# A change to a kernel

A Trainium2 kernel in raw Bass. Each change is traced through the code before it is run; then its result is given, and at the end why.

## The inputs

From the reference program:

~~~python
D_MODEL = 1024
BATCH = 1
SEQ = 256
DEPTH = 2
GRID_W = 64
CTX_LEN = 256
HEAD_DIM = 64
NORM_EPS = 1e-6
POOL_WIDTH = D_MODEL // 4
POOL_WINDOWS = (2, 4, 8, 16)
POOL_GROUP = POOL_WIDTH // 4
GLA_WIDTH = D_MODEL // 4
GLA_DK = 64
GLA_DV = 64
GLA_HEADS = GLA_WIDTH // GLA_DV
GLA_GATE_RANK = 16
GLA_GATE_NORM = 16.0
GLA_CHUNK = 64
ATTN_WIDTH = D_MODEL // 2
ATTN_Q_HEADS = ATTN_WIDTH // HEAD_DIM
ATTN_KV_HEADS = ATTN_Q_HEADS // 4
ATTN_KV_WIDTH = ATTN_KV_HEADS * HEAD_DIM
Q_BLOCK = 128
ROPE_THETA = 10000.0
MLP_HIDDEN = 4 * D_MODEL
IN_SIZES = (POOL_WIDTH,
            GLA_HEADS * GLA_DK, GLA_HEADS * GLA_DK,
            GLA_WIDTH, GLA_WIDTH,
            GLA_GATE_RANK, GLA_GATE_RANK,
            ATTN_WIDTH, ATTN_KV_WIDTH, ATTN_KV_WIDTH)
IN_WIDTH = sum(IN_SIZES)
MIX_WIDTH = POOL_WIDTH + GLA_WIDTH + ATTN_WIDTH
N_MIXERS = 2
RMS_EPS = 1e-6
L2_EPS = 1e-6
GDN_HEADS = 8
GDN_DK = 128
GDN_DV = 128
GDN_CONV = 4
GDN_CHUNK = 64
N_DIL_GROUPS = 3
def setup_inputs(seed=0):
    out = dict(first_inputs(seed))
    for name, value in second_inputs(seed + 1).items():
        if name != "x":
            out[name + "_2"] = value
    return out
def setup_inputs(seed=0):
    import zlib
    import numpy as np
    out = dict(_drawn_inputs(seed))
    spreads = {}
    factors = {'g_mix': 2.881,
     'b_gate': 7.24,
     'g_gla': 7.588,
     'g_q': 8.0,
     'g_k': 8.0,
     'norm_mix_2': 4.828,
     'norm_ffn_2': 5.134,
     'gdn_norm_w_2': 8.0,
     'dil_q_norm_2': 23.267,
     'dil_k_norm_2': 21.939}
    for name, (base, spread) in spreads.items():
        noise = np.random.default_rng([zlib.crc32(name.encode()), seed]).standard_normal(out[name].shape)
        drawn = base * np.exp(spread * noise) if base else spread * noise
        out[name] = __import__('jax').numpy.asarray(drawn.astype(out[name].dtype))
    for name, factor in factors.items():
        out[name] = (out[name] * factor).astype(out[name].dtype)
    return out
~~~

## The kernel

This version passes the check below. Parts that the changes do not touch are left out, as marked.

~~~python
from contextlib import ExitStack
import numpy as np
import concourse.bass as bass
from concourse import mybir
F32 = mybir.dt.float32
F32R = mybir.dt.float32r
U8 = mybir.dt.uint8
ALU = mybir.AluOpType
ACT = mybir.ActivationFunctionType
AX = mybir.AxisListType
D = 1024
UW = 2080
# ... lines 13 to 31 left out
    def then_inc(self, signal, *keys):
        by = signal.up(keys)
        if self.ins is not None:
            self.ins.then_inc(signal.sem, by)
class Engine:
    def __init__(self):
        self.eng, self.held, self.j, self.cap, self.squared = None, {}, 0, 10 ** 9, None
    def begin(self, eng):
        self.eng, self.held, self.j, self.cap, self.squared = eng, {}, 0, 10 ** 9, None
    def wait_ge(self, signal, key):
        if self.eng is None:
            return
        v = signal.at[key]
        if self.held.get(signal, 0) < v:
            self.held[signal] = v
            self.eng.wait_ge(signal.sem, v)
    def matmul(self, o, l, r, start, stop):
        return Made(None if self.eng is None else self.eng.matmul(o, l, r, start=start, stop=stop))
# ... lines 50 to 53 left out
    def transpose(self, o, i, idn):
        return Made(None if self.eng is None else self.eng.transpose(o, i, idn))
    def act(self, o, i, f, **k):
        return Made(None if self.eng is None else self.eng.activation(o, i, f, **k))
    def copy(self, o, i):
        return Made(None if self.eng is None else self.eng.tensor_copy(o, i))
    def tt(self, o, a, b, op):
        return Made(None if self.eng is None else self.eng.tensor_tensor(o, a, b, op))
    def ts(self, o, a, s1, s2, op0, op1=None):
        if self.eng is None:
            return Made(None)
        if s2 is None:
            return Made(self.eng.tensor_scalar(o, a, s1, None, op0))
        return Made(self.eng.tensor_scalar(o, a, s1, s2, op0, op1))
    def stt(self, o, a, s, b, op0, op1):
        return Made(None if self.eng is None else self.eng.scalar_tensor_tensor(o, a, s, b, op0, op1))
    def reduce(self, o, i, op, **k):
        return Made(None if self.eng is None else self.eng.tensor_reduce(o, i, AX.X, op, **k))
# ... lines 72 to 75 left out
    def memset(self, o, v):
        return Made(None if self.eng is None else self.eng.memset(o, v))
    def dma(self, o, i):
        return Made(None if self.eng is None else self.eng.dma_start(o, i))
# ... lines 80 to 83 left out
        self.banks, self.n = banks, 0
# ... lines 85 to 89 left out
        self.aps, self.bank, self.before, self.had = aps, {}, {}, {}
# ... lines 91 to 95 left out
    def of(self, key):
        return self.aps[self.bank[key]]
class Tile:
    def __init__(self, i, j, name, idx, k0, nk, c0, n):
        self.i, self.j, self.name, self.idx, self.k0, self.nk, self.c0, self.n = i, j, name, idx, k0, nk, c0, n
    def of(self, ap):
        return ap[:, 0:self.nk * self.n].rearrange("p (k n) -> p k n", k=self.nk)
def weave(*streams):
    live = [[0.0, 1.0 / n, g] for g, n in streams]
    while live:
        x = min(live, key=lambda y: y[0])
        x[0] += x[1]
        if next(x[2], live) is live:
            live = [y for y in live if y is not x]
# ... lines 110 to 119 left out
def program(nc, T, out):
    ctx = ExitStack()
    with ctx:
# ... lines 123 to 136 left out
        CF = sb("CF", 2304)
# ... lines 138 to 147 left out
        R8 = sb("R8", 1536)
        SM = sb("SM", 1744)
        KZ = sb("KZ", 1024)
        banks = Banks([ctx.enter_context(nc.psum_tensor(f"ps{i}", [128, 512], F32))[:, :] for i in range(8)])
# ... lines 152 to 154 left out
        def cf(i, n=128):
            return CF[:, 128 * i:128 * i + n]
        IDN, TRIF, TRIB, SSUF, SPRE, ONE16, MSKT, MSKN = [cf(i) for i in range(8)]
        LM = CF[:, 1024:1920].rearrange("p (l n) -> p l n", l=7)
        ROPE = CF[:, 1920:2048].rearrange("p (t c r i) -> p t c r i", t=2, c=2, r=2)
        at = [0]
        def small(n):
            a = at[0]
            at[0] += n
            assert at[0] <= 1744
            return SM[:, a:a + n]
        NH = small(32)
# ... lines 167 to 173 stand in the diff
        GGLA = small(128).rearrange("p (l d) -> p l d", l=2)
        GNW = small(128)
        DQK = small(128).rearrange("p (a d) -> p a d", a=2)
        ALD = small(16)
        WP = small(256).rearrange("p (l a d) -> p l a d", l=2, a=2)
        ecol = small(8)
        HM = small(2)
        s_pj = [small(8) for _ in range(4)]
        s_at = [small(24) for _ in range(2)]
        s_tn = [small(2) for _ in range(4)]
        s_gl = [small(4) for _ in range(4)]
        s_l2 = [small(16) for _ in range(2)]
        s_dg = small(16)
        s_go = [small(4) for _ in range(4)]
# ... lines 188 to 203 stand in the diff
        pe_gemm = signal("gemm")
        act_mod, pe_mod, dve_mod = signal("mod_row"), signal("mod_turn"), signal("mod_col")
        act_tn, pool_tn, dve_tn, pe_tn = [signal(n) for n in ("norm_act", "norm_rstd", "norm_dve", "norm_turn")]
        act_pj, pool_pj, dve_pj, pe_pj = [signal(n) for n in ("feat_act", "feat_pool", "feat_dve", "feat_turn")]
# ... lines 208 to 225 left out
        tiles, split_tiles, tile_of = [], [], {}
        def use(name, idx, k0, nk, c0, n, split=True):
            key = (name, idx, k0, c0)
            if key not in tile_of:
# ... lines 230 to 237 left out
                tile_of[key] = t
            return tile_of[key]
        def load_weights():
            for t in tiles:
# ... lines 242 to 248 left out
                sp.dma(t.of(t.raw), src).then_inc(w_land[t.i % NRAW], t.i)
# ... lines 250 to 252 left out
        def act_splits(upto):
            while act.j <= min(upto, act.cap, len(split_tiles) - 1):
                t = split_tiles[act.j]
                for h, a, b in halves_of(t):
# ... lines 257 to 259 left out
                    act.act(t.hi[:, a:b], t.raw[:, a:b], ACT.Copy).then_inc(act_w, ("hi", t.i, h))
# ... lines 261 to 292 left out
        def act_rows(key, ws, tls, evac=None):
            for c, w in enumerate(ws):
                for ti in tls:
                    if ti == tls[0]:
                        act_splits(tile_of[w[0], w[1], w[2], w[4]].j + 1)
# ... lines 298 to 300 left out
        def dve_rows(key, ws, tls, evac=None):
            for c, w in enumerate(ws):
                for ti in tls:
                    if ti == tls[0]:
                        dve_splits(tile_of[w[0], w[1], w[2], w[4]].j + 1)
# ... lines 306 to 319 left out
        def pe_modulate(m):
            l, ch = chunks[m]
            b = banks.take(("mod", m), ring)
            wait_free(("mod", m))
            for k0 in (0, 4):
                t = use("w_mod", l, k0, 4, 512 * ch, 512, False)
# ... lines 326 to 347 stand in the diff
            dve.wait_ge(pe_mod, ("turn", m))
            b = banks.of(("modt", m))
            dve.copy(MODC[:, l, :, ch // 2, 4 * (ch % 2):4 * (ch % 2) + 4], b[:, 0:8].rearrange("p (k s) -> p s k", s=2)).then_inc(
                dve_mod, ("free", ("modt", m)), ("col", m))
# ... lines 352 to 355 left out
        def dve_modend(l, c0, c1):
            js = slice(c0 // 2, c1 // 2)
            dve.wait_ge(dve_mod, ("col", 12 * l + c1 - 1))
            dve.wait_ge(dve_c, "cols")
            for sq in range(2):
                dve.tt(MODC[:, l, sq, js], MODC[:, l, sq, js], BMv[:, l, js], ALU.add).then_inc(dve_mod, ("bias", l, c1))
            dve.wait_ge(dve_mod, ("bias", l, c1))
            for j in range(2):
                if c0 <= 6 * j + 2 < c1:
                    for sq in range(2):
                        dve.stt(GS[:, l, sq, j, :], MODC[:, l, sq, 3 * j + 1, :], 1.0, VCv[:, j, l, :], ALU.add, ALU.mult).then_inc(
                            dve_mod, ("gain", l, j))
        def pe_mods(ms):
            for m in ms:
                pe_modulate(m)
                yield
                pe_modturn(m)
                yield
        def act_mods(ms):
            for m in ms:
                act_modulate(m)
                yield
                yield
        def dve_mods(ms):
            for m in ms:
# ... lines 381 to 388 stand in the diff
            return GS[:, l, ti // 2, j, :], MODC[:, l, ti // 2, 3 * j, :], ("gain", l, j)
        def block(t, ti):
            wide = t in ("in0", "mlp0", "in1", "mlp1")
# ... lines 392 to 400 left out
        def pool_rstd(t, ti):
            s = s_tn[ti]
            pool.wait_ge(act_tn, ("sq", t, ti, 1))
            pool.tt(s[:, 0:1], s[:, 0:1], s[:, 1:2], ALU.add).then_inc(pool_tn, ("sum", t, ti))
            pool.wait_ge(pool_tn, ("sum", t, ti))
            pool.ts(s[:, 0:1], s[:, 0:1], 1.0 / D, EPS, ALU.mult, ALU.add).then_inc(pool_tn, ("mean", t, ti))
            pool.wait_ge(pool_tn, ("mean", t, ti))
            pool.tt(s[:, 0:1], s[:, 0:1], NH[:, 0:1], ALU.pow).then_inc(pool_tn, ("rstd", t, ti))
        def dve_norm(t, ti, had=None, row=None):
            dve.wait_ge(pool_tn, ("rstd", t, ti))
            if had is not None:
                dve.wait_ge(pe_tn, ("turn", t, had, 1))
                if row is None:
                    dve.wait_ge(dve_tn, ("lo", t, had, 1))
            xb, s = XNb[ti % 2], s_tn[ti][:, 0:1]
            if row is None:
                dve.ts(xb, XRt[:, ti, :], s, None, ALU.mult).then_inc(dve_tn, ("xn", t, ti))
            else:
                dve.stt(xb, XRt[:, ti, :], s, row, ALU.mult, ALU.mult).then_inc(dve_tn, ("xn", t, ti))
        def pe_norm(t, ti):
            xb = XNb[ti % 2]
            for h in range(2):
# ... lines 423 to 426 left out
                for i in range(4):
                    k = 4 * h + i
                    m = pe.transpose(b[:, 128 * i:128 * i + 128], xb[:, 128 * k:128 * k + 128], IDN)
                m.then_inc(pe_tn, ("turn", t, ti, h))
        def act_turned(t, ti, modulated):
            hi, _, cs = block(t, ti)
            xb = XNb[ti % 2]
            for h in range(2):
                ks = slice(4 * h, 4 * h + 4)
                b = banks.of(("tn", t, ti, h))
                act.wait_ge(pe_tn, ("turn", t, ti, h))
                if not modulated:
                    act.act(hi[:, ks, cs], h4(b), ACT.Copy).then_inc(act_tn, ("hi", t, ti, h))
# ... lines 440 to 450 left out
                act.act(hi[:, ks, cs], h4(xb[:, 512 * h:512 * h + 512]), ACT.Copy).then_inc(act_tn, ("hi", t, ti, h))
        def dve_turned(t, ti, modulated):
            hi, lo, cs = block(t, ti)
            xb = XNb[ti % 2]
            if modulated:
                g, sh, done = gain_of(t, ti)
                b = banks.of(("tn", t, ti, 1))
                dve.wait_ge(pe_tn, ("turn", t, ti, 1))
# ... lines 459 to 481 left out
        def small_loads():
# ... lines 483 to 493 left out
            yield DQK[:, 0, :], T["dil_q_norm_2"][0, :].partition_broadcast(128)
            yield DQK[:, 1, :], T["dil_k_norm_2"][0, :].partition_broadcast(128)
            yield ALD[:, 0:8], T["gdn_a_log_2"][0, :].partition_broadcast(128)
            yield ALD[:, 8:16], T["gdn_dt_bias_2"][0, :].partition_broadcast(128)
        def sp_start():
            sp.dma(CROW[0:1, :], T["c_ctx"].rearrange("(a n) -> a n", a=1)).then_inc(ld_c, "c_ctx")
            sp.dma(CROW[1:2, :], T["c"]).then_inc(ld_c, "c")
            sp.dma(CF[:, 0:128], T["cf"][:, 0:128]).then_inc(ld_id, "idn")
        def pe_start():
            b = banks.take("crow", ring)
            pe.wait_ge(act_c, "silu")
            pe.wait_ge(ld_id, "idn")
            for k in range(8):
                m = pe.transpose(b[:, 2 * k:2 * k + 2], CROW[:, 128 * k:128 * k + 128], IDN[0:2, 0:2])
            m.then_inc(pe_c, "crow")
            pe.wait_ge(dve_c, "sc")
# ... lines 510 to 516 left out
            pe.wait_ge(ld_small, "all")
            pe.transpose(b[:, 0:68], vr[0:68, :], IDN[0:68, 0:68])
            pe.transpose(b[:, 128:224], v_ap[0:96, 1, :], IDN[0:96, 0:96])
            pe.transpose(b[:, 256:352], CWR, IDN[0:96, 0:96]).then_inc(pe_c, "cols")
            for ti in range(4):
                pe_norm("in0", ti)
        def act_start():
            act.dma(XRt[:, 2:4, :], T["x"][0].rearrange("(t p) d -> p t d", p=128)).then_inc(ld_x, "x")
            act.dma(XRt[:, 0:2, :], T["ctx"][0].rearrange("(t p) d -> p t d", p=128)).then_inc(ld_ctx, "ctx")
            act.wait_ge(ld_c, "c")
            act.act(CROW, CROW, ACT.Silu).then_inc(act_c, "silu")
            for o, i in small_loads():
                m = act.dma(o, i)
                m.then_inc(ld_small, "all")
            for ti in range(4):
                act.wait_ge(*((ld_ctx, "ctx") if ti < 2 else (ld_x, "x")))
                for c in range(2):
# ... lines 534 to 540 stand in the diff
            for ti in range(4):
                act_turned("in0", ti, True)
            act_splits(1)
# ... lines 544 to 551 stand in the diff
                dve_modturn(m)
            b = banks.of("cols")
            dve.wait_ge(pe_c, "cols")
            dve.copy(VC, b[:, 0:68])
            dve.copy(BMC, b[:, 128:224])
            dve.copy(CWC, b[:, 256:352]).then_inc(dve_c, ("free", "cols"), "cols")
            dve_modend(0, 0, 4)
            for ti in range(4):
                dve_turned("in0", ti, True)
                if ti < 2:
# ... lines 562 to 570 stand in the diff
            pool.memset(KZ[:, :], 0.0).then_inc(pool_c, "kz")
            pool.wait_ge(dve_c, "wz")
            for l in range(2):
                for d in range(2):
                    pool.dma(WG[16 * d:16 * d + 16, l, 256 * d:256 * d + 256], T["w_gate"][l, d]).then_inc(ld_wg, "all")
                    pool.dma(WG[32:33, l, 256 * d:256 * d + 256], T["b_gate"][l, d:d + 1, :]).then_inc(ld_wg, "all")
# ... lines 577 to 601 left out
        COLS = {"akv": (1824, 256), "aq": (1312, 512), "gr": (1024, 288), "pq": (0, 512), "kv": (512, 512)}
        NAMES = ("akv", "aq", "gr", "pq", "kv")
        def tls_of(name, l):
            return UPD[l] if name in ("aq", "pq") else ALLT
        def proj_spec(name, l):
            return spec("w_in", l, 0, 8, *COLS[name])
        PSTEPS = [[(n, c, ti) for n in NAMES for c in range(2) for ti in tls_of(n, l)] for l in range(2)]
        TURNED = [(l, n, ti) for l in range(2) for n in NAMES for ti in tls_of(n, l) if n != "kv" or ti in UPD[l]]
# ... lines 610 to 627 left out
        def pe_feature(l, n, ti):
# ... lines 629 to 632 left out
            if n in ("akv", "aq"):
                pe.wait_ge(dve_pj, ("row", l, n, ti))
                for a in range(1 if n == "akv" else 4):
                    m = pe.transpose(b[:, 128 * a:128 * a + 128], st[:, 128 * a:128 * a + 128], IDN)
            elif n == "gr":
                pe.wait_ge(act_pj, ("row", l, n, ti))
                m = pe.transpose(b[0:32, 0:128], st[:, 0:32], IDN)
            else:
                pe.wait_ge(act_pj if n == "pq" else dve_pj, ("row", l, n, ti))
                for a in range(2):
                    m = pe.transpose(b[:, 128 * a:128 * a + 128], st[:, 128 * a:128 * a + 128], IDN)
            m.then_inc(pe_pj, ("turn", l, n, ti))
# ... lines 645 to 650 left out
                        act_splits(tile_of["w_in", l, 4 * c, COLS[n][0]].j + 1)
# ... lines 652 to 656 left out
        def act_given(l, n, ti):
            ps = banks.of(((n, l), ti))
            act.wait_ge(pe_gemm, ("acc", (n, l), ti))
            if n in ("akv", "aq", "gr", "pq"):
                st, had, s = st_of(l, n, ti)
                if had:
                    act.wait_ge(pe_pj, ("turn", *had))
# ... lines 664 to 666 left out
            elif n == "gr":
                m = act.act(st[:, 0:32], ps[:, 256:288], ACT.Copy)
                if ti in UPD[l]:
                    m.then_inc(act_pj, ("row", l, n, ti))
                    act.act(UG[:, ti, :], ps[:, 0:256], ACT.Silu).then_inc(act_pj, ("free", ((n, l), ti)), ("silu", l, ti))
                else:
                    m.then_inc(act_pj, ("free", ((n, l), ti)), ("row", l, n, ti))
            elif n == "pq":
                act.act(PU[:, ti, :], ps[:, 0:256], ACT.Copy).then_inc(act_pj, ("p", l, ti))
                act.act(st[:, 0:256], ps[:, 256:512], ACT.Copy).then_inc(act_pj, ("free", ((n, l), ti)), ("row", l, n, ti))
        def act_feature(l, n, ti):
# ... lines 678 to 682 left out
            act.wait_ge(pe_pj, ("turn", l, n, ti))
# ... lines 684 to 688 left out
            elif n == "aq":
                act.act(QT[:, :, cs], h4(b), ACT.Copy, scale=0.125).then_inc(act_pj, free, ("qt", l, ti))
            else:
                to, scale, what = (GQT, 0.125, "gq") if n == "pq" else (GKT, 1.0, "gk")
                act.act(to[:, :, cs], b[:, 0:256].rearrange("p (a t) -> p a t", a=2), ACT.Copy, scale=scale).then_inc(
                    act_pj, free, (what, l, ti))
        def pool_project(l):
            steps = PSTEPS[l]
            for s in range(len(steps) + LAG):
                if s < len(steps) and steps[s][1] == 1:
                    n, c, ti = steps[s]
                    if n in ("akv", "aq"):
# ... lines 701 to 703 left out
                        pool.ts(sv, sv, 1.0 / 64, EPS, ALU.mult, ALU.add).then_inc(pool_pj, ("mean", l, n, ti))
                        pool.wait_ge(pool_pj, ("mean", l, n, ti))
                        pool.tt(sv, sv, NH[:, 0:nh], ALU.pow).then_inc(pool_pj, ("rstd", l, n, ti))
                    elif n == "gr" and ti in UPD[l]:
                        pool.wait_ge(act_pj, ("silu", l, ti))
                        pool.wait_ge(ld_small, "all")
# ... lines 710 to 712 left out
        def dve_project(l):
            steps = PSTEPS[l]
            for s in range(len(steps) + LAG):
# ... lines 716 to 718 left out
                        dve_splits(tile_of["w_in", l, 4 * c, COLS[n][0]].j + 1)
# ... lines 720 to 724 left out
                if r := given(steps, s - LAG):
                    if r[0] == "gr":
                        b = banks.of(("f", l, "gr", r[2]))
                        dve.wait_ge(pe_pj, ("turn", l, "gr", r[2]))
                        dve.copy(RT[0:32, 128 * r[2]:128 * r[2] + 128], b[0:32, 0:128]).then_inc(
                            dve_pj, ("free", ("f", l, "gr", r[2])), ("rt", l, r[2]))
                yield
        def dve_given(l, n, ti):
            ps = banks.of(((n, l), ti))
            if n in ("akv", "aq"):
# ... lines 735 to 737 left out
                if n == "akv":
                    dve.copy(UA[:, ti, :], ps[:, 128:256]).then_inc(dve_pj, ("av", l, ti))
                dve.reduce(s[:, 0:nh], st[:, 0:64 * nh].rearrange("p (h d) -> p h d", h=nh), ALU.add).then_inc(dve_pj, ("sum", l, n, ti))
            elif n == "kv":
# ... lines 742 to 744 left out
                if ti < 2:
                    if ti in UPD[l]:
                        dve.copy(UK[:, ti, :], ps[:, 0:256])
                    else:
                        dve.copy(UK[:, ti, :], ps[:, 0:256]).then_inc(dve_pj, free, ("gv", l, ti))
                if ti in UPD[l]:
                    st, had, _ = st_of(l, n, ti)
                    if had:
                        dve.wait_ge(pe_pj, ("turn", *had))
                    dve.copy(st[:, 0:256], ps[:, 0:256]).then_inc(dve_pj, free, ("gv", l, ti), ("row", l, n, ti))
        def dve_qk(l, n, ti):
# ... lines 756 to 772 left out
            dve.wait_ge(ld_small, "all")
            m = dve.tt(v, v, mid(GQK[:, l, 0 if n == "aq" else 1, :], nh), ALU.mult)
            if ti < 2:
                m.then_inc(dve_pj, ("row", *k))
# ... lines 777 to 781 left out
            dve.wait_ge(ld_cf, "cf")
# ... lines 783 to 791 left out
            dve.tt(x4[:, :, :, 1, :], x4[:, :, :, 1, :], s4[:, :, :, 1, :], ALU.add).then_inc(dve_pj, ("row", *k))
        UNITS = [[(sq, qt, h) for sq in SEQS[l] for qt in range(2) for h in range(8)] for l in range(2)]
        def pe_attention(l):
# ... lines 795 to 834 left out
        def act_attention(l):
            units = UNITS[l]
            for step in range(len(units) + 3):
                if step < len(units):
                    sq, qt, h = units[step]
                    nk, ti = 2 + 2 * sq, 2 * sq + qt
                    s = s_at[ti % 2]
                    act.wait_ge(dve_at, ("mx", l, step))
                    if step >= 4:
                        act.wait_ge(pe_at, ("pt", l, step - 4))
                    act.act(PBb[step % 4][:, 0:128 * nk], banks.of(("s", l, step))[:, 0:128 * nk], ACT.Exp, bias=s[:, h:h + 1],
                            accum_out=s[:, 8 + h:9 + h]).then_inc(act_at, ("free", ("s", l, step)), ("e", l, step))
                yield
                u = step - 2
                if 0 <= u < len(units) and u % 2 == 0:
                    n = 128 * (2 + 2 * units[u][0])
                    act.wait_ge(pe_at, ("pt", l, u))
                    if u >= 2:
                        act.wait_ge(pe_at, ("o", l, u - 2))
                    act.act(PTb[0][:, 0:n], banks.of(("pt", l, u))[:, 0:n], ACT.Copy).then_inc(act_at, ("free", ("pt", l, u)), ("p", l, u))
                yield
                yield
        def dve_attention(l):
            units = UNITS[l]
            for step in range(len(units) + 3):
                if step < len(units):
                    sq, qt, h = units[step]
                    nk, ti = 2 + 2 * sq, 2 * sq + qt
                    dve.wait_ge(pe_at, ("s", l, step))
                    dve.reduce(s_at[ti % 2][:, h:h + 1], banks.of(("s", l, step))[:, 0:128 * nk], ALU.max, negate=True).then_inc(
                        dve_at, ("mx", l, step))
                yield
                u = step - 2
                if 0 <= u < len(units) and u % 2:
                    n = 128 * (2 + 2 * units[u][0])
                    dve.wait_ge(pe_at, ("pt", l, u))
                    if u >= 2:
                        dve.wait_ge(pe_at, ("o", l, u - 2))
                    dve.copy(PTb[1][:, 0:n], banks.of(("pt", l, u))[:, 0:n]).then_inc(dve_at, ("free", ("pt", l, u)), ("p", l, u))
                yield
                u = step - 3
                if 0 <= u < len(units) and units[u][2] == 7:
                    sq, qt, h = units[u]
                    ti = 2 * sq + qt
                    s = s_at[ti % 2]
                    dve.wait_ge(act_at, ("e", l, u))
                    dve.reciprocal(s[:, 16:24], s[:, 8:16]).then_inc(dve_at, ("rc", l, ti))
                    dve.wait_ge(dve_at, ("rc", l, ti))
                    dve.wait_ge(pe_at, ("o", l, u))
                    ao = XN[:, 512 * ti:512 * ti + 512]
                    dve.tt(ao.rearrange("p (h d) -> p h d", h=8), banks.of(("o", l, ti)).rearrange("p (h d) -> p h d", h=8),
                           last(s[:, 16:24], 64), ALU.mult).then_inc(dve_at, ("free", ("o", l, ti)), ("ao", l, ti))
                yield
        def projected(l):
            return ("used", tile_of["w_in", l, 4, COLS["kv"][0]].i)
        def pe_attended(l):
            for ti in UPD[l]:
                b = banks.take(("at", l, ti), ring)
                wait_free(("at", l, ti))
                pe.wait_ge(dve_at, ("ao", l, ti))
                for i in range(4):
                    m = pe.transpose(b[:, 128 * i:128 * i + 128], XN[:, 512 * ti + 128 * i:512 * ti + 128 * i + 128], IDN)
                m.then_inc(pe_mx, ("at", l, ti))
                yield
        def act_attended(l):
            act.wait_ge(pe_gemm, projected(l))
            for ti in UPD[l]:
                act.wait_ge(pe_mx, ("at", l, ti))
                act.act(MH[:, 4:8, 128 * ti:128 * ti + 128], h4(banks.of(("at", l, ti))), ACT.Copy).then_inc(act_mx, ("at", l, ti))
                yield
        def dve_attended(l):
            for ti in UPD[l]:
                cs = slice(128 * ti, 128 * ti + 128)
                dve.wait_ge(act_mx, ("at", l, ti))
                dve.tt(ML[:, 4:8, cs], h4(banks.of(("at", l, ti))), MH[:, 4:8, cs].bitcast(F32), ALU.subtract).then_inc(
                    dve_mx, ("free", ("at", l, ti)), ("at", l, ti))
                yield
        def pe_pooling(l):
            for sq in SEQS[l]:
                mp = XNb[sq]
                b = banks.take(("pm", l, sq), ring)
                wait_free(("pm", l, sq))
                pe.wait_ge(ld_pm, "pm")
                pe.wait_ge(act_pj, ("p", l, 2 * sq + 1))
                for g in range(4):
                    o = b[64 * (g % 2):64 * (g % 2) + 64, 256 * (g // 2):256 * (g // 2) + 256]
                    for tin in range(2):
                        m = pe.matmul(o, PU[:, 2 * sq + tin, 64 * g:64 * g + 64], PMv[:, tin, g, :], tin == 0, tin == 1)
                m.then_inc(pe_mx, ("pm", l, sq))
                yield
                for hf in range(2):
                    p = slice(64 * hf, 64 * hf + 64)
                    b = banks.take(("pw", l, sq, hf), ring)
                    wait_free(("pw", l, sq, hf))
                    pe.wait_ge(act_mx, ("pm", l, sq))
                    pe.wait_ge(ld_small, "all")
                    for a in range(2):
                        m = pe.matmul(b[p, 256 * a:256 * a + 256], WP[p, l, a, :], mp[p, 256 * a:256 * a + 256], True, True)
                    m.then_inc(pe_mx, ("pw", l, sq, hf))
                yield
        def act_pooling(l):
            for sq in SEQS[l]:
                mp = XNb[sq]
                act.wait_ge(pe_mx, ("pm", l, sq))
                act.wait_ge(pe_mx, ("at", l, UPD[l][-1]))
                act.act(mp[:, 0:512], banks.of(("pm", l, sq)), ACT.Copy).then_inc(act_mx, ("free", ("pm", l, sq)), ("pm", l, sq))
                yield
                for hf in range(2):
                    p = slice(64 * hf, 64 * hf + 64)
                    act.wait_ge(dve_mx, ("ps", l, sq, hf))
                    act.act(MH[p, 0:2, 256 * sq:256 * sq + 256], mp[p, 512:1024].rearrange("p (a t) -> p a t", a=2), ACT.Copy).then_inc(
                        act_mx, ("ps", l, sq, hf))
                yield
        def dve_pooling(l):
            for sq in SEQS[l]:
                mp = XNb[sq]
                yield
                for hf in range(2):
                    p = slice(64 * hf, 64 * hf + 64)
                    b = banks.of(("pw", l, sq, hf))
                    dve.wait_ge(pe_mx, ("pw", l, sq, hf))
                    for a in range(2):
                        m = dve.ts(mp[p, 512 + 256 * a:768 + 256 * a], b[p, 256 * a:256 * a + 256], SPC[p, l, a:a + 1], None, ALU.mult)
                    m.then_inc(dve_mx, ("free", ("pw", l, sq, hf)), ("ps", l, sq, hf))
                for hf in range(2):
                    p = slice(64 * hf, 64 * hf + 64)
                    cs = slice(256 * sq, 256 * sq + 256)
                    dve.wait_ge(act_mx, ("ps", l, sq, hf))
                    dve.tt(ML[p, 0:2, cs], mp[p, 512:1024].rearrange("p (a t) -> p a t", a=2), MH[p, 0:2, cs].bitcast(F32),
                           ALU.subtract).then_inc(dve_mx, ("pool", l, sq))
                yield
# ... lines 966 to 1008 left out
        def pe_gla(l, sq):
# ... lines 1010 to 1120 left out
        def act_gla(l, sq):
            g = View(l, sq)
            M, did, V, G = pe_gl[sq], act_gl[sq], dve_gl[sq], pool_gl[sq]
            def of(*k):
                return banks.of(("gla", l, sq, *k)), ("free", ("gla", l, sq, *k))
# ... lines 1126 to 1208 left out
        def dve_gla(l, sq):
            g = View(l, sq)
            M, A, did, G = pe_gl[sq], act_gl[sq], dve_gl[sq], pool_gl[sq]
            def of(*k):
                return banks.of(("gla", l, sq, *k)), ("free", ("gla", l, sq, *k))
# ... lines 1214 to 1648 left out
        def dve_ab():
            for ti in TLS:
                dve.wait_ge(pe_gemm, ("ab", ti))
                dve.copy(AB[:, ti - 2, :], banks.of(("ab", ti))[:, 0:16]).then_inc(dve_gd, ("free", ("ab", ti)), ("ab", ti))
# ... lines 1653 to 1662 left out
        def act_conv(c):
# ... lines 1664 to 1666 left out
            for f in range(2):
# ... lines 1668 to 1674 left out
                act.act(raws_of(cc)[:, 3:259], b[:, 256 * f:256 * f + 256], ACT.Copy).then_inc(act_gd, ("raw", cc), *said)
# ... lines 1676 to 1679 left out
        def dve_conv(c):
            dve_splits(tile_of["gdn_w_in_2", 0, 0, 256 * c].j + 1)
            for f in range(2):
# ... lines 1683 to 1685 left out
                dve.ts(q, r[:, 0:256], CWv[:, 0, cc:cc + 1], None, ALU.mult).then_inc(dve_gd, ("conv", cc, 0))
                for w in range(1, 4):
                    dve.wait_ge(dve_gd, ("conv", cc, w - 1))
                    dve.stt(q, r[:, w:w + 256], CWv[:, w, cc:cc + 1], q, ALU.mult, ALU.add).then_inc(dve_gd, ("conv", cc, w))
# ... lines 1690 to 1722 left out
        def dve_l2(c0, scale):
# ... lines 1724 to 1727 left out
            dve.ts(r, banks.of(("l2s", c0))[:, 0:16], 16.0 * scale, EPS * scale, ALU.mult, ALU.add).then_inc(
# ... lines 1729 to 1755 left out
        def dve_gates_of_rule():
            sv = s_dg.rearrange("p (t h) -> p t h", t=2)
            dve.wait_ge(dve_gd, ("ab", 3))
            dve.tt(Av, Av, mid(ALD[:, 8:16], 2), ALU.add).then_inc(dve_gd, "dt")
            dve.wait_ge(act_gd, "be")
            dve.ts(BE, BE, 1.0, None, ALU.add).then_inc(dve_gd, "be1")
# ... lines 1762 to 1764 left out
            dve.stt(Av, Av, 0.0, sv, ALU.max, ALU.add).then_inc(dve_gd, "sp")
# ... lines 1766 to 1769 left out
            dve.ts(Av, Av, -16.0, None, ALU.mult).then_inc(dve_gd, "g")
# ... lines 1771 to 1804 left out
        def pe_inverses():
# ... lines 1806 to 1825 left out
            for li in range(1, 7):
# ... lines 1827 to 1846 left out
                for gi in range(4):
# ... lines 1848 to 1850 left out
                    for i in range(4):
                        m = pe.transpose(b[:, SL[i]], TTb[gi][:, SL[i]], IDN)
                    m.then_inc(pe_iv, ("t", li, gi))
                yield
        def act_inverses():
# ... lines 1856 to 1861 left out
            for li in range(1, 7):
                for gi in range(4):
# ... lines 1864 to 1866 left out
                    act.act(CP[gi], banks.of(("c", li, gi))[:, 0:256], ACT.Copy).then_inc(act_iv, ("free", ("c", li, gi)), ("c", li, gi))
# ... lines 1868 to 1870 left out
                    continue
                for gi in range(4):
                    act.wait_ge(pe_iv, ("t", li, gi))
                    act.act(half(TB[gi], 0, li), half(banks.of(("t", li, gi)), 0, li), ACT.Copy).then_inc(
# ... lines 1875 to 1880 stand in the diff
                engine.wait_ge(pe_iv, ("mt", gi))
            elif li:
                engine.wait_ge(pe_iv, ("c", li - 1, gi))
            engine.tt(h4(EXb[gi]), h4(NB[gi]), mid(LM[:, li, :], 4), ALU.mult).then_inc(did, ("mask", li, gi))
# ... lines 1885 to 1900 left out
        def dve_inverses():
# ... lines 1902 to 1915 left out
            for gi in range(4):
                dve.wait_ge(pool_iv if gi % 2 else dve_iv, ("mask", 0, gi))
                dve.tt(h4(TB[gi]), mid(IDN, 4), h4(EXb[gi]), ALU.subtract).then_inc(dve_iv, ("t", gi))
                dve.wait_ge(pe_iv, ("mt", gi))
                dve.tt(h4(TTb[gi]), mid(IDN, 4), h4(banks.of(("mt", gi))), ALU.subtract).then_inc(
# ... lines 1921 to 2377 left out
        def dve_dproject():
            dve.wait_ge(pe_gemm, ("acc", (("fd", 0), 1), 3))
            for s in range(len(DSTEPS)):
# ... lines 2381 to 2384 left out
                if c == 1 and kind == "qk":
                    n, _, sv = nrm_of(x, ti)
                    dve.wait_ge(act_pj, ("dsq", x, ti))
                    dve.reduce(sv, n.rearrange("p (h d) -> p h d", h=8), ALU.add).then_inc(dve_pj, ("dsum", x, ti))
                if c == 1 and kind == "v" and ti == 3:
                    dve.wait_ge(pe_gemm, ("acc", ("dv", x), ti))
                    dve.copy(VD[:, 1, 512 * x:512 * x + 512], banks.of((("dv", x), ti))).then_inc(dve_pj, ("free", (("dv", x), ti)), ("dv", x))
# ... lines 2392 to 2443 left out
        def act_dattention():
            for step in range(len(DUNITS) + 3):
# ... lines 2446 to 2454 left out
                if 0 <= u < len(DUNITS):
# ... lines 2456 to 2459 left out
                    act.act(PTd[u % 2][:, 0:n], banks.of(("dp", u, 0))[:, 0:n], ACT.Copy).then_inc(
                        act_at, ("free", ("dp", u, 0)), ("dp", u, 0))
                u = step - 3
                if 0 <= u < len(DUNITS) and u % 4 == 3:
# ... lines 2464 to 2466 left out
                    act.act(OH[:, c, :], banks.of(("do", c))[:, 0:256], ACT.Copy).then_inc(act_at, ("doh", c))
        def dve_dattention():
            dve.wait_ge(ld_di, "di")
            for step in range(len(DUNITS) + 3):
                if step < len(DUNITS):
# ... lines 2472 to 2477 left out
                    for g in range(3):
                        b = banks.of(("ds", g // 2, step))
                        o = b[:, 256 * g:256 * g + n] if g < 2 else b[:, 0:n]
                        dve.stt(lg[:, n * g:n * g + n], DI[:, qt, g, 0:n], -slope(g, h), o, ALU.mult, ALU.add).then_inc(
                            dve_at, ("dl", step), *([("free", ("ds", g // 2, step))] if g else []))
                    dve.wait_ge(dve_at, ("dl", step))
                    dve.reduce(s[:, 0:1], lg[:, 0:3 * n], ALU.max, negate=True).then_inc(dve_at, ("dm", step))
                u = step - 1
                if 0 <= u < len(DUNITS):
# ... lines 2487 to 2491 left out
                    dve.ts(p[:, 0:3 * n], p[:, 0:3 * n], s[:, 2:3], None, ALU.mult).then_inc(dve_at, ("dn", u))
                u = step - 2
                if 0 <= u < len(DUNITS) and DUNITS[u][1]:
# ... lines 2495 to 2497 left out
                    dve.copy(PTd[u % 2][:, 512:768], banks.of(("dp", u, 4))[:, 0:256]).then_inc(
# ... lines 2499 to 2629 left out
        def left(l):
            return len(PSTEPS[l]) + LAG - solo(l)
        def souls(l):
            return 3 * (len(UNITS[l]) + 3)
# ... lines 2634 to 2642 stand in the diff
            pe_start()
            for l in range(2):
                gring.set(0, 1, 2, 3)
                ring.set(4, 5, 6)
                p = pe_project(l)
# ... lines 2648 to 2661 stand in the diff
                pe_mlp(l)
            pe_final()
            ring.set(5, 6, 7)
            oring.set(4)
# ... lines 2666 to 2671 left out
            pe_dattention()
            ring.set(4, 5, 6)
            pe_out("do", DIL_OUT, rows_of("dil"), dil_need, "ffn1")
            pe_ffn(1, None)
# ... lines 2676 to 2692 stand in the diff
            act_gdn()
            act_ffn(0, "dil")
            act_dproject()
            act_dattention()
            act_out("do", DIL_OUT, "ffn1")
            act_ffn(1, None)
# ... lines 2699 to 2714 stand in the diff
            dve_gdn()
            dve_ffn(0, "dil")
            dve_dproject()
            dve_dattention()
            dve_out("do", DIL_OUT, "ffn1")
            dve_ffn(1, None)
        def pool_program():
            pool_start()
            for l in range(2):
                run(pool_project(l))
                if l == 0:
                    weave((pool_gla(l, 0), 28), (pool_gla(l, 1), 26))
                else:
# ... lines 2728 to 2733 stand in the diff
            pool_gdn()
            pool.wait_ge(dve_tn, ("xn", "ffn0", 3))
            pool_row("dil")
            pool_out("dil")
# ... lines 2738 to 2741 left out
        def sp_program():
            sp_start()
            load_weights()
            for ti in TLS:
                for c in range(2):
                    sp.wait_ge(dve_rs, ("x", "end", c, ti))
                sp.dma(out[0, 128 * ti - 256:128 * ti - 128, :], XRt[:, ti, :]).then_inc(st_out, "end")
            sp.wait_ge(st_out, "end")
# ... lines 2750 to 2756 left out
        banks.had = {}
# ... lines 2758 to 2778 left out
def constants():
# ... lines 2780 to 2796 left out
    cf = np.concatenate(cols, axis=1).astype(f)
# ... lines 2798 to 2835 left out
~~~

## The check

Each version is built for the chip and then run in the instruction-level simulator with its race detector on. The run must end, and the outputs must be finite and agree with the reference within bounds. A version can fail by a data race, a semaphore race, a deadlock, NaN or inf, wrong values, a read of memory that it has not written, or a refusal by the build. The simulator fills memory that was never written with NaN and refuses most reads of bytes that still belong to an earlier tile.

## Change 1, to the kernel above

~~~diff
--- before.py
+++ after.py
@@ -167,7 +167,6 @@
         VC = small(68)
         BMC = small(96)
         CWC = small(96)
-        SC2 = small(16).rearrange("p (k s) -> p k s", k=8)
         MODC = small(192).rearrange("p (l s j k) -> p l s j k", l=2, s=2, j=6)
         GS = small(64).rearrange("p (l s j k) -> p l s j k", l=2, s=2, j=2)
         GQK = small(256).rearrange("p (l a d) -> p l a d", l=2, a=2)
@@ -188,16 +187,18 @@
         s_da = [small(3) for _ in range(8)]
         RT = R8[:, 0:512]
         WG = R8[:, 512:1536].rearrange("p (l n) -> p l n", l=2)
-        ROWS = R8[64:66, 0:1024]
+        ROWS = CF[:, 1024:1536]
+        SC2 = CF[:, 1536:1792].rearrange("p (k s) -> p k s", k=8)
+        SEL = CF[:, 1792:1794]
         CROW = AR[0:2, 0:1024]
         signals = []
         def signal(name, by=1):
             s = Signal(ctx.enter_context(nc.semaphore(name)), by)
             signals.append(s)
             return s
-        ld_c, ld_id, ld_x, ld_ctx, ld_small, ld_wg, ld_cf, ld_mu, ld_pm, ld_gf, ld_row, ld_di, st_out = [
+        ld_c, ld_id, ld_x, ld_ctx, ld_small, ld_wg, ld_cf, ld_mu, ld_pm, ld_gf, ld_row, ld_di, ld_lm, st_out = [
             signal(n, 16) for n in ("ld_c", "ld_id", "ld_x", "ld_ctx", "ld_small", "ld_wg", "ld_cf", "ld_mu", "ld_pm",
-                                    "ld_gf", "ld_row", "ld_di", "st_out")]
+                                    "ld_gf", "ld_row", "ld_di", "ld_lm", "st_out")]
         w_land = [signal(f"w_land{i}", 16) for i in range(NRAW)]
         act_c, dve_c, pe_c, pool_c = [signal(n) for n in ("act_const", "dve_const", "pe_const", "pool_const")]
         act_w, dve_w = signal("w_hi"), signal("w_lo")
@@ -326,22 +327,19 @@
                 v = t.of(t.raw)
                 pe.wait_ge(w_land[t.i % NRAW], t.i)
                 for k in range(4):
-                    i = pe.matmul(b[64:66, :], SC2[:, k0 + k, :], v[:, k, :], k0 + k == 0, k0 + k == 7)
+                    i = pe.matmul(b[32 * k:32 * k + 32, :], SC2[:, k0 + k, :], v[:, k, :], k0 == 0, k0 == 4)
                 i.then_inc(pe_gemm, ("used", t.i), ("mod", m))
         def act_modulate(m):
             act.wait_ge(pe_gemm, ("mod", m))
-            if m >= 2:
-                act.wait_ge(pe_mod, ("turn", m - 2))
-            h = m % 2
-            act.act(ROWS[:, 512 * h:512 * h + 512], banks.of(("mod", m))[64:66, :], ACT.Copy).then_inc(
-                act_mod, ("free", ("mod", m)), ("row", m))
+            if m >= 1:
+                act.wait_ge(pe_mod, ("turn", m - 1))
+            act.act(ROWS, banks.of(("mod", m)), ACT.Copy).then_inc(act_mod, ("free", ("mod", m)), ("row", m))
         def pe_modturn(m):
-            h = m % 2
             b = banks.take(("modt", m), ring)
             wait_free(("modt", m))
             pe.wait_ge(act_mod, ("row", m))
             for i in range(4):
-                o = pe.transpose(b[:, 2 * i:2 * i + 2], ROWS[:, 512 * h + 128 * i:512 * h + 128 * i + 128], IDN[64:66, 64:66])
+                o = pe.matmul(b[:, 2 * i:2 * i + 2], ROWS[:, 128 * i:128 * i + 128], SEL, True, True)
             o.then_inc(pe_mod, ("turn", m))
         def dve_modturn(m):
             l, ch = chunks[m]
@@ -381,8 +379,8 @@
                 yield
                 dve_modturn(m)
                 l, ch = chunks[m]
-                if ch == 11:
-                    dve_modend(l, 4 if l == 0 else 0, 12)
+                if ch in (3, 11):
+                    dve_modend(l, 0 if ch == 3 else 4, ch + 1)
                 yield
         def gain_of(t, ti):
             l, j = {"in0": (0, 0), "mlp0": (0, 1), "in1": (1, 0), "mlp1": (1, 1)}[t]
@@ -534,7 +532,8 @@
                     act_square("in0", ti, c, 7)
             for m in range(4):
                 act_modulate(m)
-            act.dma(CF[:, 128:2048], T["cf"][:, 128:2048]).then_inc(ld_cf, "cf")
+            act.dma(CF[:, 128:1024], T["cf"][:, 128:1024]).then_inc(ld_cf, "cf")
+            act.dma(CF[:, 1920:2048], T["cf"][:, 1920:2048]).then_inc(ld_cf, "cf")
             act.wait_ge(pe_c, "crow")
             act.dma(AR[:, 2048:3072], T["mu"]).then_inc(ld_mu, "mu")
             act.dma(PMD[:, :], T["pm"]).then_inc(ld_pm, "pm")
@@ -544,8 +543,12 @@
         def dve_start():
             dve.memset(R8[0:33, 512:1536], 0.0).then_inc(dve_c, "wz")
             dve.memset(RT[32:33, :], 1.0).then_inc(dve_c, "ones")
+            dve.memset(SC2, 0.0).then_inc(dve_c, "sc0")
+            dve.wait_ge(ld_id, "idn")
+            dve.reduce(SEL, IDN.rearrange("p (g c) -> p c g", g=4)[:, 0:2, :], ALU.add).then_inc(dve_c, "sel")
             dve.wait_ge(pe_c, "crow")
-            dve.copy(SC2, banks.of("crow")[:, 0:16].rearrange("p (k s) -> p k s", k=8)).then_inc(dve_c, ("free", "crow"), "sc")
+            dve.wait_ge(dve_c, "sc0")
+            dve.copy(SC2[:, :, 0:2], banks.of("crow")[:, 0:16].rearrange("p (k s) -> p k s", k=8)).then_inc(dve_c, ("free", "crow"), "sc")
             dve_norm("in0", 0)
             dve_norm("in0", 1)
             for m in range(4):
@@ -562,9 +565,10 @@
                     dve_norm("in0", ti + 2, ti)
             dve.wait_ge(ld_mu, "mu")
             dve.copy(MU[:, :], AR[:, 2048:3072]).then_inc(dve_c, "mu")
-            dve.wait_ge(ld_cf, "cf")
-            dve.ts(HM[:, 0:1], LM[:, 6, 0:1], -1.0, 1.0, ALU.mult, ALU.add)
-            dve.copy(HM[:, 1:2], LM[:, 6, 0:1]).then_inc(dve_c, "hm")
+            for x in range(2):
+                dve.memset(HM[0:64, x:x + 1], 1.0 - x)
+                m = dve.memset(HM[64:128, x:x + 1], 1.0 * x)
+            m.then_inc(dve_c, "hm")
             dve_splits(1)
         def pool_start():
             pool.memset(NH, -0.5).then_inc(pool_c, "nh")
@@ -1875,6 +1879,7 @@
                         act_iv, ("free", ("t", li, gi)), ("t", li, gi))
                 yield
         def mask(engine, did, li, gi):
+            engine.wait_ge(ld_lm, "lm")
             engine.wait_ge(dve_iv, ("n", gi))
             if li == 1:
                 engine.wait_ge(dve_iv, ("t", gi))
@@ -2634,9 +2639,9 @@
         def chain(*gs):
             for g in gs:
                 yield from g
-        M1, M2 = range(4, 12), range(12, 24)
-        def projections_cap(engine):
-            engine.cap = tile_of["w_in", 0, 4, COLS["kv"][0]].j
+        MODS = [(range(4, 12), range(12, 16)), (range(16, 20), range(20, 24))]
+        def projections_cap(engine, l):
+            engine.cap = tile_of["w_in", l, 4, COLS["kv"][0]].j
         def pe_program():
             gring.set(0, 1, 2, 3)
             ring.set(4, 5, 6)
@@ -2648,14 +2653,14 @@
                 advance(p, solo(l))
                 ring.set(5, 6, 7)
                 oring.set(4)
-                weave((p, left(l)), (pe_attention(l), souls(l)), *([(pe_mods(M1), 16)] if l == 0 else []))
+                weave((p, left(l)), (pe_attention(l), souls(l)), (pe_mods(MODS[l][0]), 2 * len(MODS[l][0])))
                 grings[0].set(0, 1, 5)
                 grings[1].set(2, 3, 6)
                 ring.set(4, 7)
                 if l == 0:
-                    weave((chain(pe_attended(l), pe_pooling(l)), 8), (pe_gla(l, 0), 28), (pe_gla(l, 1), 26), (pe_mods(M2), 24))
+                    weave((chain(pe_attended(l), pe_pooling(l)), 8), (pe_gla(l, 0), 28), (pe_gla(l, 1), 26), (pe_mods(MODS[0][1]), 8))
                 else:
-                    weave((chain(pe_attended(l), pe_gla(l, 0), pe_pooling(l)), 7), (pe_gla(l, 1), 26))
+                    weave((chain(pe_attended(l), pe_gla(l, 0), pe_pooling(l)), 7), (pe_gla(l, 1), 26), (pe_mods(MODS[1][1]), 8))
                 gring.set(0, 1, 2, 3)
                 ring.set(4, 5, 6)
                 pe_wout(l)
@@ -2676,17 +2681,16 @@
         def act_program():
             act_start()
             for l in range(2):
-                if l == 0:
-                    projections_cap(act)
+                projections_cap(act, l)
                 p = act_project(l)
                 advance(p, solo(l))
-                weave((p, left(l)), (act_attention(l), souls(l)), *([(act_mods(M1), 16)] if l == 0 else []))
+                weave((p, left(l)), (act_attention(l), souls(l)), (act_mods(MODS[l][0]), 2 * len(MODS[l][0])))
                 if l == 0:
-                    weave((chain(act_attended(l), act_pooling(l)), 8), (act_gla(l, 0), 28), (act_gla(l, 1), 26), (act_mods(M2), 24))
+                    weave((chain(act_attended(l), act_pooling(l)), 8), (act_gla(l, 0), 28), (act_gla(l, 1), 26), (act_mods(MODS[0][1]), 8))
                     act.wait_ge(dve_gl[1], ("lo", 0, 1))
-                    act.cap = 10 ** 9
                 else:
-                    weave((chain(act_attended(l), act_gla(l, 0), act_pooling(l)), 7), (act_gla(l, 1), 26))
+                    weave((chain(act_attended(l), act_gla(l, 0), act_pooling(l)), 7), (act_gla(l, 1), 26), (act_mods(MODS[1][1]), 8))
+                act.cap = 10 ** 9
                 act_wout(l)
                 act_mlp(l)
             act_final()
@@ -2699,16 +2703,15 @@
         def dve_program():
             dve_start()
             for l in range(2):
-                if l == 0:
-                    projections_cap(dve)
+                projections_cap(dve, l)
                 p = dve_project(l)
                 advance(p, solo(l))
-                weave((p, left(l)), (dve_attention(l), souls(l)), *([(dve_mods(M1), 16)] if l == 0 else []))
+                weave((p, left(l)), (dve_attention(l), souls(l)), (dve_mods(MODS[l][0]), 2 * len(MODS[l][0])))
                 if l == 0:
-                    weave((chain(dve_attended(l), dve_pooling(l)), 8), (dve_gla(l, 0), 28), (dve_gla(l, 1), 26), (dve_mods(M2), 24))
-                    dve.cap = 10 ** 9
+                    weave((chain(dve_attended(l), dve_pooling(l)), 8), (dve_gla(l, 0), 28), (dve_gla(l, 1), 26), (dve_mods(MODS[0][1]), 8))
                 else:
-                    weave((chain(dve_attended(l), dve_gla(l, 0), dve_pooling(l)), 7), (dve_gla(l, 1), 26))
+                    weave((chain(dve_attended(l), dve_gla(l, 0), dve_pooling(l)), 7), (dve_gla(l, 1), 26), (dve_mods(MODS[1][1]), 8))
+                dve.cap = 10 ** 9
                 dve_wout(l)
                 dve_mlp(l)
             dve_final()
@@ -2728,6 +2731,8 @@
                     pool.wait_ge(pe_at, ("s", 1, len(UNITS[1]) - 1))
                     pool_row("gdn")
                     run(pool_gla(l, 0), pool_gla(l, 1))
+                    pool.wait_ge(pe_mod, ("turn", 23))
+                    pool.dma(CF[:, 1024:1920], T["cf"][:, 1024:1920]).then_inc(ld_lm, "lm")
                 pool_wout(l)
                 pool_mlp(l)
             pool_final()
~~~

### Trace

1. Hunks in order.
- SC2 leaves SM (16 columns saved).
- ROWS becomes `CF[:, 1024:1536]`, SC2 becomes `CF[:, 1536:1792]` (8 x 32) and SEL becomes `CF[:, 1792:1794]`. All three lie inside LM's range 1024:1920.
- New semaphore `ld_lm`.
- `pe_modulate` writes four 32-row strips of a bank. `act_modulate` copies the whole bank into one buffer. `pe_modturn` multiplies by SEL.
- `dve_mods` calls `dve_modend` at ch 3 and ch 11.
- The `cf` load is split in two and skips LM.
- `dve_start` builds SC2, SEL and HM without LM.
- `mask` waits on `ld_lm`.
- MODS spreads chunks 4-23 over both layers, and the caps now cover layer 1.
- Pool loads LM after `("turn", 23)`.

2. Names and widths. The signal list has 14 targets (ld_c, id, x, ctx, small, wg, cf, mu, pm, gf, row, di, lm, st_out) and 14 strings. SC2 is 256 columns with k=8, so s=32. SEL ends at 1794, below 1920. Fewer columns of SM are used. One more semaphore is small against the 256 on the core, of which some are reserved, though the full count is not printed.

3. Matmul strips. For k0=0, k=0..3, the outputs are `b[0:32]`, `b[32:64]`, `b[64:96]` and `b[96:128]`, each with `start` true. For k0=4 each gets `start` false and `stop` true. Do four open groups in one bank clear one another? The Trainium skill's PSUM page says `first_mm` clears the bank only over the 32-partition quadrants written, and that groups in different quadrants are independent. Each strip fills exactly one quadrant, so strip k holds chunk k plus chunk k+4. Start partition 96 is among the allowed column-tile positions 0/32/64/96. The stationary operand is [128, 32], the moving one [128, 512], and the output is one bank.

4. Is every byte ACT now reads written? All 128 rows are written by the four strips. Strip rows 2..31 come from SC2 columns 2..31, which `dve.memset(SC2, 0.0)` zeroes, so they are finite zeros. The copy into `SC2[:, :, 0:2]` is preceded by `dve.wait_ge(dve_c, "sc0")`, so the overlapping writes are ordered. PE waits `(dve_c, "sc")`, whose count comes after sc0.

5. SEL. `IDN.rearrange("p (g c) -> p c g", g=4)[:, 0:2, :]` has shape [128, 2, 4] with element (p, c, g) = IDN[p, 32g+c]. The sum over g is 1 exactly when p mod 32 equals c. DVE waits `ld_id` first. The input and output are fp32 SBUF, free-axis reduction. PE reads SEL only after "sc", which increments the same `dve_c` later in DVE order than "sel".

6. Turn. `pe.matmul(b[:, 2i:2i+2], ROWS[:, 128i:...], SEL, True, True)` gives out[j, c] = sum over p of ROWS[p, 128i+j] * SEL[p, c], that is, rows c, 32+c, 64+c and 96+c added. That is the full eight-chunk sum for row c, in the [128, 2] layout the transpose gave. The repeated `start` clears bits only, and the earlier columns keep their data. `dve_modturn` reads columns 0:8, all written.

7. One ROWS buffer. For m=1, ACT waits ("turn", 0). For m=23 it waits ("turn", 22). PE's turn m waits ("row", m). The increment sits on the last of four matmuls, and the TensorE page says they complete in order. Overwriting is closed. Could it lock up? In `pe_mods` the order is modulate(m), turn(m), modulate(m+1), so turn m-1 never depends on row m. In `pe_start` the order for m=0..3 is in the omitted lines 510-516. A one-step lag would also hold: with ring 4,5,6, crow takes 4, mod0 takes 5, mod1 takes 6 and turn0 takes 4, freed by crow. An order that issued all four modulates first would be troublesome, and that is not visible.

8. DVE side of the mods. For l=0, m=4..11, ch 11 calls `dve_modend(0, 4, 12)`. For l=1, m=15 (ch 3) calls `(1, 0, 4)`: it waits ("col", 15), takes js 0:2, and gives gain j=0. m=23 calls `(1, 4, 12)`: js 2:6, gain j=1 because 8 lies in 4..12. Each column gets its bias once. "in1" needs MODC parts 0 and 1, finished in layer 0's GLA weave, and `gain_of` gives ("gain", 1, 0). Parts 2 to 5 are done before `dve_wout(1)`. The key ("bias", 1, 12) still exists.

9. The split load. `ld_cf` now gets two increments of 16 under one key, as the "all" keys of `ld_small` do. If the key holds the last count, the wait is for 32, the full total. Constants 1-7 (128:1024) and ROPE (1920:2048) are covered.

10. The removed `dve.wait_ge(ld_cf, "cf")` in `dve_start`: which later DVE reads leaned on it? The rope code has its own `dve.wait_ge(ld_cf, "cf")` and runs in layer 0's first group for ti >= 2, before the GLA masks. IDN is covered by `ld_id`.

11. HM. Before, column 1 was LM[:, 6, 0] and column 0 its complement. Level 6 of seven doubling masks over 128 joins two 64-blocks, so column 0 should be 1 for rows 64..127. The memsets give HM[0:64] = (1, 0) and HM[64:128] = (0, 1), which agrees. The code building LM is omitted. The last memset carries "hm", in DVE FIFO order.

12. Late LM load. Pool waits ("turn", 23), count 24 from PE alone. At that point the last SC2, ROWS and SEL reads on PE are complete in order, and ACT's row 23 was waited for by PE. No ACT or DVE write to the range remains. Readers go through `mask`, which waits `ld_lm` for whichever engine runs it. Does Pool's wait form a cycle? Pool has already issued `pool_gla(1, ...)`, and turn 23 is inside PE's layer 1 GLA weave before `pe_wout(1)`, so nothing it needs lies behind Pool's wait.

13. Weaves. PE, ACT and DVE each get 2*len(MODS[l][0]) for the first stream, 16 then 8, and 8 for the second; each generator yields twice per m. With ring 4,7 in layer 1, the modulate bank is freed by ACT in the same numbered step, and the turn bank by DVE in step 2m+1. The "at" banks are likewise freed in their own step. The pooling step that takes both banks comes after earlier holders' steps.

14. Split queues. In layer 1, w_mod tiles now sit between w_in and w_out tiles. Could ACT or DVE block on an unlanded w_out tile while PE awaits a row? `projections_cap(engine, l)` stops at the last w_in tile (kv, k0=4) and lifts only after the weave, for both engines. Inside the projection, layer 1 has four m's over the attention against eight in layer 0, so look-ahead crosses fewer w_mod tiles. NRAW is not printed.

15. Weighing. No certain fault appears. The riskiest new access is the reuse of LM's bytes for ROWS, SC2 and SEL, closed by `pool.wait_ge(pe_mod, ("turn", 23))` before the load and `engine.wait_ge(ld_lm, "lm")` before the reads. The residual risk is a deadlock from the unseen `pe_start` order or raw-slot depth. The forecast is a pass.

Verdict before the run: it passes the check (chance of passing: 82 in 100).

### Result

The version passed the check. It also gave the right result on a Trainium2 chip.

## Why change 1 passed

A near version deadlocked:

~~~text
DeadlockException: Deadlock detected!
simulate(): machine quiescent with 17 timeline(s) still parked — deadlock:
  core 0 I-12464: parked on SemWait { wait: SyncWait { sync_type: semaphore, id: 116, ant_name: Some("w_land2"), wait_mode: sem_ge_imm, wait_value: Some(560), wait_reg: None }, receive_overhead_ns: 4 }
  core 0 I-15116: parked on SemWait { wait: SyncWait { sync_type: semaphore, id: 121, ant_name: Some("w_hi"), wait_mode: sem_ge_imm, wait_value: Some(113), wait_reg: None }, receive_overhead_ns: 7 }
[cut]
~~~

From that version to this one:

~~~diff
--- before.py
+++ after.py
@@ -2641,6 +2641,6 @@
                 yield from g
         MODS = [(range(4, 12), range(12, 16)), (range(16, 20), range(20, 24))]
-        def projections_cap(engine):
-            engine.cap = tile_of["w_in", 0, 4, COLS["kv"][0]].j
+        def projections_cap(engine, l):
+            engine.cap = tile_of["w_in", l, 4, COLS["kv"][0]].j
         def pe_program():
             gring.set(0, 1, 2, 3)
@@ -2682,6 +2682,5 @@
             act_start()
             for l in range(2):
-                if l == 0:
-                    projections_cap(act)
+                projections_cap(act, l)
                 p = act_project(l)
                 advance(p, solo(l))
@@ -2690,7 +2689,7 @@
                     weave((chain(act_attended(l), act_pooling(l)), 8), (act_gla(l, 0), 28), (act_gla(l, 1), 26), (act_mods(MODS[0][1]), 8))
                     act.wait_ge(dve_gl[1], ("lo", 0, 1))
-                    act.cap = 10 ** 9
                 else:
                     weave((chain(act_attended(l), act_gla(l, 0), act_pooling(l)), 7), (act_gla(l, 1), 26), (act_mods(MODS[1][1]), 8))
+                act.cap = 10 ** 9
                 act_wout(l)
                 act_mlp(l)
@@ -2705,6 +2704,5 @@
             dve_start()
             for l in range(2):
-                if l == 0:
-                    projections_cap(dve)
+                projections_cap(dve, l)
                 p = dve_project(l)
                 advance(p, solo(l))
@@ -2712,7 +2710,7 @@
                 if l == 0:
                     weave((chain(dve_attended(l), dve_pooling(l)), 8), (dve_gla(l, 0), 28), (dve_gla(l, 1), 26), (dve_mods(MODS[0][1]), 8))
-                    dve.cap = 10 ** 9
                 else:
                     weave((chain(dve_attended(l), dve_gla(l, 0), dve_pooling(l)), 7), (dve_gla(l, 1), 26), (dve_mods(MODS[1][1]), 8))
+                dve.cap = 10 ** 9
                 dve_wout(l)
                 dve_mlp(l)
~~~

The riskiest place is the load order of layer 1. The kernel before the change ran all modulation chunks at the start or beside layer 0, so layer 1 needed no cap. MODS now puts chunks 16 to 23 beside layer 1's attention and GLA, so their unsplit w_mod tiles come among and after the w_in tiles. ACT and DVE look one split tile ahead through `act_splits(tile_of[...].j + 1)` and its DVE twin.

At the last kv tile, that look-ahead reaches a tile which SP loads only after w_mod tiles. PE must consume those tiles to free raw slots. PE in turn needs ACT and DVE to go on with attention and with the modulation rows. `engine.cap = tile_of["w_in", l, 4, COLS["kv"][0]].j` stops the look-ahead at the last w_in tile, and `act.cap = 10 ** 9` and `dve.cap = 10 ** 9` come only after the GLA weave.

The near version set the cap for layer 0 only. Its run parked I-12464 on `w_land2` at 560, which is 35 increments of 16, and I-15116 on `w_hi` at 113. Likely the first is a splitter waiting for a load behind such tiles, and the second waits for a split not yet made. The message names neither engine nor tile. The rule comes from the code: each engine issues in program order, and raw slots are reused.

The trace in hindsight. The forecast was right. Step 14 decided it: it asked whether the look-ahead could block on an unlanded tile while PE awaits a row, and closed that with the cap for layer 1. Step 15 ranked the reuse of LM's bytes as the riskiest access, while the near run shows that the cap was a place where it really broke. Steps 7 and 13 rested on left-out lines for the order in `pe_start` and the bank order, step 9 on the left-out key handling, step 11 on the unseen contents of LM, and step 14 had no value for NRAW. The simulator pass settles these doubts for the simulator, and the right result on the chip agrees with it there.

To carry over. When work that consumes unsplit tiles from a shared load ring is moved beside another layer, check that each engine's look-ahead split is capped there too, before any tile loaded behind that work, and that the cap is lifted only after it.
